# A change to a kernel

A Trainium2 kernel in Tile. Each change is traced through the code before it is run; then its result is given, and at the end why.

## The inputs

From the reference program:

~~~python
D_MODEL = 1024
BATCH = 1
SEQ = 256
DEPTH = 2
N_MIXERS = 2
N_LAYERS_A = (DEPTH + 1) // 2
N_LAYERS_B = DEPTH // 2
D_FF = 2752
FFN_HALF = 0.5
ROPE_THETA = 500000.0
ROT_FRAC = 4
Q_BLOCK = 128
EPS = 1e-6
N_MOD = 9
A_HEADS = 16
A_HEAD_DIM = 64
A_KV_DIM = 64
IDX_HEADS = 8
IDX_DIM = 64
TOPK_MAX = 256
A_Q = A_HEADS * A_HEAD_DIM
A_IN = A_Q + 2 * A_KV_DIM + IDX_HEADS * IDX_DIM + IDX_DIM + IDX_HEADS
B_HEADS = 8
B_HEAD_DIM = 64
B_V_DIM = 2 * B_HEAD_DIM
B_QK = 2 * B_HEADS * B_HEAD_DIM
B_IN = 2 * B_QK + B_HEADS * B_V_DIM
kernel_name = "hybrid_dsa_diffattn_macaron_adaln"
_drawn_inputs = setup_inputs
def setup_inputs(seed: int = 0) -> dict:
    key = jax.random.key(seed)
    ks = jax.random.split(key, 18)
    f32 = jnp.float32
    def nrm(k, shape, fan_in, scale=1.0):
        return jax.random.normal(k, shape, f32) * (scale * fan_in ** -0.5)
    x = jax.random.normal(ks[0], (BATCH, SEQ, D_MODEL), f32)
    c = jax.random.normal(ks[1], (BATCH, D_MODEL), f32)
    offsets = jax.random.randint(ks[2], (BATCH, 1), 0, 1024, dtype=jnp.int32)
    positions = offsets + jnp.arange(SEQ, dtype=jnp.int32)[None, :]
    return {
        "x": x,
        "c": c,
        "positions": positions,
        "ada_w": nrm(ks[3], (DEPTH, D_MODEL, N_MOD * D_MODEL), D_MODEL, 0.5),
        "ada_b": 0.02 * jax.random.normal(ks[4], (DEPTH, N_MOD * D_MODEL), f32),
        "pre_norm": 1.0 + 0.05 * jax.random.normal(ks[5], (DEPTH, 3, D_MODEL), f32),
        "post_norm": 1.0 + 0.05 * jax.random.normal(ks[6], (DEPTH, 3, D_MODEL), f32),
        "ffn_w_gate": nrm(ks[7], (DEPTH, 2, D_MODEL, D_FF), D_MODEL),
        "ffn_w_up": nrm(ks[8], (DEPTH, 2, D_MODEL, D_FF), D_MODEL),
        "ffn_w_down": nrm(ks[9], (DEPTH, 2, D_FF, D_MODEL), D_FF),
        "dsa_w_in": nrm(ks[10], (N_LAYERS_A, D_MODEL, A_IN), D_MODEL),
        "dsa_w_out": nrm(ks[11], (N_LAYERS_A, A_HEADS * A_KV_DIM, D_MODEL), A_HEADS * A_KV_DIM),
        "diff_w_in": nrm(ks[12], (N_LAYERS_B, D_MODEL, B_IN), D_MODEL),
        "diff_w_out": nrm(ks[13], (N_LAYERS_B, B_HEADS * B_V_DIM, D_MODEL), B_HEADS * B_V_DIM),
        "diff_lambda": 0.1 * jax.random.normal(ks[14], (N_LAYERS_B, 4, B_HEAD_DIM), f32),
        "diff_subln": 1.0 + 0.05 * jax.random.normal(ks[15], (N_LAYERS_B, B_V_DIM), f32),
    }
def setup_inputs(seed=0):
    import zlib
    import numpy as np
    out = dict(_drawn_inputs(seed))
    spreads = {}
    factors = {}
    for name, (base, spread) in spreads.items():
        noise = np.random.default_rng([zlib.crc32(name.encode()), seed]).standard_normal(out[name].shape)
        drawn = base * np.exp(spread * noise) if base else spread * noise
        out[name] = __import__('jax').numpy.asarray(drawn.astype(out[name].dtype))
    for name, factor in factors.items():
        out[name] = (out[name] * factor).astype(out[name].dtype)
    return out
~~~

## The kernel

This version passes the check below. Parts that the changes do not touch are left out, as marked.

~~~python
import math
from contextlib import ExitStack
import concourse.bass as bass
import concourse.tile as tile
from concourse import mybir
from concourse._compat import with_exitstack
F32 = mybir.dt.float32
F32R = mybir.dt.float32r
I32 = mybir.dt.int32
AF = mybir.ActivationFunctionType
OP = mybir.AluOpType
AX = mybir.AxisListType
PSUM = bass.MemoryType.PSUM
D = 1024
DFF = 2752
EPS = 1e-6
EPS_COL = 0.032
INV_FREQ = [500000.0 ** (-i / 16.0) for i in range(0, 16, 2)]
NEG = -1e30
LAM_INIT = 0.8 - 0.6 * math.exp(-0.3 * 1)
HALF = 480
JOINT = [[960, 512], [1472, 512], [1984, 512], [2496, 256]]
LAG = 5
WBUFS = 7
RAWBUFS = 5
URGENT = 300
LAGX = 2
LAGN = 3
FDEL = [1, 3]
SETUP = [54, 60]
APRI = 0
TPRI = [200, 200]
BGSTART = [29, 2, 0, 0, 0, 4]
BGEND = [2, 2, 6, 5, 6, 0]
PEJ = [3, 2, 2, 3]
PIECES = [(i * 256, 256) for i in range(4)]
BIGBUFS = 11
MODBUFS = 5
BGCUM = [20, 24, 40, 55, 60, 64]
def bcast_rows(ap, n):
    return bass.AP(tensor=ap.tensor, offset=ap.offset, ap=[[0, 128], [1, n]])
@with_exitstack
def trunk(ctx, tc, x, c, positions, ada_w, ada_b, pre_norm, post_norm, ffn_w_gate, ffn_w_up,
          ffn_w_down, dsa_w_in, dsa_w_out, diff_w_in, diff_w_out, diff_lambda, diff_subln, out):
    nc = tc.nc
    consts = ctx.enter_context(tc.tile_pool(name="consts", bufs=1))
    wpool = ctx.enter_context(tc.tile_pool(name="wpool", bufs=WBUFS))
    rawp = ctx.enter_context(tc.tile_pool(name="rawp", bufs=RAWBUFS))
    actp = ctx.enter_context(tc.tile_pool(name="actp", bufs=1))
    tmpp = ctx.enter_context(tc.tile_pool(name="tmpp", bufs=4))
    small = ctx.enter_context(tc.tile_pool(name="small", bufs=2))
    psum = ctx.enter_context(tc.tile_pool(name="psum", bufs=1, space=PSUM))
    def urgent():
        return tc.high_priority(offset=URGENT)
    def tmp(name, shape=(128, 1024), dt=F32):
        return tmpp.tile(list(shape), dt, name=name, tag="tmp")
    def big(name, shape, dt=F32):
        return actp.tile(list(shape), dt, name=name, tag="big", bufs=BIGBUFS)
    def acc_tile(name):
        return psum.tile([128, 2, 512], F32, name=name, tag="acc", bufs=2)
    def tr_tile(name):
        return psum.tile([128, 4, 128], F32, name=name, tag="tr", bufs=2)
    def s_tile(name):
        return psum.tile([128, 4, 128], F32, name=name, tag="sc", bufs=2)
    def half(hf):
        return slice(hf * 512, (hf + 1) * 512)
    def flat(t):
        return t.rearrange("p a b -> p (a b)")
    HT = consts.tile([128, 2, 2, 8, 128], F32R, name="HT")
    crow = consts.tile([128, 8], F32, name="crow")
    nc.sync.dma_start(crow, c.rearrange("o (p j) -> (o p) j", j=8))
    X = []
    for t in range(2):
        xt = consts.tile([128, D + 2], F32, name=f"x{t}")
        nc.vector.memset(xt[:, D:D + 2], EPS_COL)
        X.append(xt)
    epsc = consts.tile([128, 1], F32, name="epsc")
    nc.vector.memset(epsc, EPS)
    jp = tmp("jp", (128, 128), I32)
    nc.gpsimd.iota(jp, pattern=[[1, 128]], base=0, channel_multiplier=-1)
    ident = consts.tile([128, 128], F32, name="ident")
    nc.vector.tensor_scalar(ident, jp, 0.0, None, op0=OP.is_equal)
    negc = consts.tile([128, 256], F32, name="negc")
    nc.vector.memset(negc[:, 0:128], 0.0)
    nc.vector.tensor_scalar(negc[:, 128:256], jp, 0.0, -NEG, op0=OP.is_gt, op1=OP.mult)
    ones = consts.tile([128, 128], F32, name="ones")
    nc.vector.memset(ones, 1.0)
    onesr = consts.tile([128, 128], F32R, name="onesr")
    nc.vector.tensor_copy(onesr, ones)
    mhalf = consts.tile([128, 8], F32, name="mhalf")
    nc.vector.memset(mhalf, -0.5)
    scond = consts.tile([128, 8], F32, name="scond")
    nc.scalar.activation(scond, crow, AF.Silu)
    cos2 = consts.tile([128, 2, 16], F32, name="cos2")
    sin2 = consts.tile([128, 2, 16], F32, name="sin2")
    lamneg = consts.tile([128, 1], F32, name="lamneg")
    sublnc = consts.tile([128, 1], F32, name="sublnc")
    def setup_rope():
        pi = small.tile([128, 2], I32, name="pi", bufs=1)
        nc.sync.dma_start(pi, positions.rearrange("o (t p) -> p (o t)", p=128))
        pf = small.tile([128, 2], F32, name="pf", bufs=1)
        nc.vector.tensor_copy(pf, pi)
        invf = small.tile([128, 8], F32, name="invf", bufs=1)
        for i in range(8):
            nc.vector.memset(invf[:, i:i + 1], INV_FREQ[i])
        ang = small.tile([128, 2, 8], F32, name="ang", bufs=1)
        for t in range(2):
            nc.vector.tensor_scalar(ang[:, t, :], invf, pf[:, t:t + 1], None, op0=OP.mult)
        kk = small.tile([128, 2, 8], F32, name="kk", bufs=1)
        magic = 12582912.0
        nc.vector.tensor_scalar(kk, ang, 1.0 / (2 * math.pi), magic, op0=OP.mult, op1=OP.add)
        nc.vector.tensor_scalar(kk, kk, magic, None, op0=OP.subtract)
        c1 = 6.28125
        c2 = math.floor((2 * math.pi - c1) * 2 ** 19) / 2 ** 19
        c3 = 2 * math.pi - c1 - c2
        for cc in (c1, c2, c3):
            nc.vector.scalar_tensor_tensor(ang, kk, -cc, ang, op0=OP.mult, op1=OP.add)
        nc.vector.tensor_scalar(ang, ang, math.pi, -math.pi, op0=OP.min, op1=OP.max)
        an = small.tile([128, 2, 8], F32, name="an", bufs=1)
# ... lines 120 to 126 left out
    def setup_diff():
        lb = small.tile([128, 4, 64], F32, name="lb", bufs=1)
        nc.sync.dma_start(lb.rearrange("p a b -> p (a b)"), bcast_rows(diff_lambda, 256))
        pr = small.tile([128, 2, 64], F32, name="lpr", bufs=1)
        nc.vector.tensor_tensor(pr, lb[:, 0:4:2, :], lb[:, 1:4:2, :], op=OP.mult)
        sm = small.tile([128, 2], F32, name="lsm", bufs=1)
        nc.vector.tensor_reduce(sm, pr, AX.X, OP.add)
        nc.scalar.activation(sm, sm, AF.Exp)
        nc.vector.tensor_tensor(lamneg, sm[:, 1:2], sm[:, 0:1], op=OP.subtract)
        nc.vector.tensor_scalar(lamneg, lamneg, -LAM_INIT, None, op0=OP.add)
        nc.sync.dma_start(sublnc, diff_subln.rearrange("o d -> d o"))
        nc.vector.tensor_scalar(sublnc, sublnc, 1.0 - LAM_INIT, None, op0=OP.mult)
    blocks = []
    block_of = []
    def add_matrix(w, k_tot, c0, n, r0=0):
        for k0 in range(0, k_tot, 256):
            rows = min(256, k_tot - k0)
            for j in range((rows + 127) // 128):
                block_of.append((len(blocks), j))
            blocks.append((w, r0 + k0, rows, c0, n, False))
    def add_joint(w, c0, n):
        rows = 128 * 1024 // n
        for k0 in range(0, D, rows):
            block_of.append((len(blocks), 0))
            blocks.append((w, k0, rows, c0, n, True))
    def add_ffn(l, s):
        gate, up, down = ffn_w_gate[l, s], ffn_w_up[l, s], ffn_w_down[l, s]
        if (l, s) == (0, 0):
            for k0 in range(0, D, 256):
                b = len(blocks)
                block_of.extend([(b, 0), (b + 1, 0), (b, 1), (b + 1, 1)])
                blocks.append((gate, k0, 256, 0, 2 * HALF, False))
                blocks.append((up, k0, 256, 0, HALF, False))
            add_matrix(up, D, HALF, HALF)
        else:
            add_matrix(gate, D, 0, 2 * HALF)
            add_matrix(up, D, 0, 2 * HALF)
        for c0, n in JOINT:
            add_joint(gate, c0, n)
            add_joint(up, c0, n)
        add_matrix(down, 2 * HALF, 0, D)
        add_matrix(down, DFF - 2 * HALF, 0, D, r0=2 * HALF)
# ... lines 169 to 179 left out
    W = {}
    def halves_of(raw, hl):
        nc.scalar.copy(hl[0], raw)
        nc.vector.tensor_tensor(hl[1], raw, hl[0].bitcast(F32), op=OP.subtract)
    def make_block(b):
        w, k0, rows, c0, n, joint = blocks[b]
        src = w[k0:k0 + rows, c0:c0 + n]
        if joint:
            raw = rawp.tile([128, rows // 128, n], F32, name="raw", tag="raw")
            nc.sync.dma_start(raw, src.rearrange("(j p) n -> p j n", p=128))
            hl = wpool.tile([128, 2, rows // 128, n], F32R, name="wj", tag="whl")
            halves_of(raw, (hl[:, 0], hl[:, 1]))
            return [hl]
        raw = rawp.tile([128, 2, 1024], F32, name="raw", tag="raw")
        full = rows // 128
        rest = rows - full * 128
        nc.sync.dma_start(raw[:, 0:full, 0:n], src[0:full * 128].rearrange("(j p) n -> p j n", p=128))
        if rest:
            for p in (0, 64):
                nc.sync.dma_start(raw[p:p + 64, full, 0:n], src[full * 128:rows])
        made = []
        for j in range(full + (1 if rest else 0)):
            r = 128 if j < full else rest
            hl = wpool.tile([128, 2, 1024], F32R, name="whl", tag="whl")
            nc.scalar.copy(hl[:, 0, 0:n], raw[:, j, 0:n])
            nc.vector.tensor_tensor(hl[0:r, 1, 0:n], raw[0:r, j, 0:n], hl[0:r, 0, 0:n].bitcast(F32), op=OP.subtract)
            made.append(hl)
        return made
    def weight(i):
        b, j = block_of[i]
        if b not in W:
            W[b] = make_block(b)
        return W[b][j]
    pos = [0, 0]
    def mm(t, acc, a_hl, k, halves, first, last, rows=128):
        w = weight(pos[t])
        pos[t] += 1
        hi = a_hl[0:rows, 0, k, :]
        lo = a_hl[:, 1, k, :]
        seq = []
        if rows == 128:
            steps = ((hi, 0, 128), (hi, 1, 128), (lo, 0, 128))
        else:
            steps = ((a_hl[:, 0, k, :], 0, 128), (hi, 1, rows))
        for lhs, part, r in steps:
            c0 = 0
            for hf, n in enumerate(halves):
                seq.append((hf, lhs, w[0:r, part, c0:c0 + n], n))
                c0 += n
        if last:
            seq.sort(key=lambda m: m[0])
        seen = set()
        for i, (hf, lhs, rhs, n) in enumerate(seq):
            nc.tensor.matmul(acc[:, hf, 0:n], lhs, rhs, start=(first and hf not in seen),
                             stop=(last and i % 3 == 2))
            seen.add(hf)
    def mm_joint(acc, k0, n, first, last):
        w = weight(pos[0])
        pos[0] += 1
        pos[1] += 1
        kt = 1024 // n
        nb = n // 128
        a = acc.rearrange("p a (b m) -> p (a b) m", m=256)
        for j in range(kt):
            for b in range(nb):
                for i, (wp, hp) in enumerate(((0, 0), (0, 1), (1, 0))):
                    nc.tensor.matmul(a[:, b, :], w[:, wp, j, b * 128:(b + 1) * 128], HT[:, :, hp, k0 + j, :],
                                     start=(first and j == 0 and i == 0 and b % 2 == 0),
                                     stop=(last and j == kt - 1 and i == 2), skip_group_check=True)
    MOD = {}
    def mod_tile(n, name):
        MOD.setdefault(n, {})[name] = t = consts.tile([128, D], F32, name=name, tag="mod", bufs=MODBUFS)
        return t
    def ada_items(n, part):
        l, s = divmod(n, 3)
        c0 = (3 * s + part) * D
        box = {}
        def begin():
            box["a"] = a = mod_tile(n, ("sh", "g", "pg")[part])
            nc.gpsimd.memset(a, 0.0)
            nc.sync.dma_start(a[0:1, :], ada_b[l:l + 1, c0:c0 + 1024])
        def go(i):
            raw = rawp.tile([128, 2, 1024], F32, name="araw", tag="raw")
            nc.sync.dma_start(raw, ada_w[l, :, c0:c0 + 1024].rearrange("(p j) n -> p j n", j=8)[:, 2 * i:2 * i + 2, :])
            a = box["a"]
            with tc.high_priority(offset=APRI):
                for j in range(2):
                    nc.vector.scalar_tensor_tensor(a, raw[:, j, :], scond[:, 2 * i + j:2 * i + j + 1], a,
                                                   op0=OP.mult, op1=OP.add)
        def end():
            a = box["a"]
            hl = rawp.tile([128, 2, 1024], F32R, name="ahl", tag="raw")
            if part:
                pb = tmp("pnb")
                nc.sync.dma_start(pb, bcast_rows((post_norm if part == 2 else pre_norm)[l, s], D))
            nc.scalar.copy(hl[:, 0, :], a)
            nc.vector.tensor_tensor(hl[:, 1, :], a, hl[:, 0, :].bitcast(F32), op=OP.subtract)
            m = a
            for hf in range(2):
                sl = half(hf)
                ps = tr_tile("ps_m")
                nc.tensor.matmul(flat(ps), onesr, hl[:, 0, sl], start=True, stop=False)
                nc.tensor.matmul(flat(ps), onesr, hl[:, 1, sl], start=False, stop=True)
                if part == 0:
                    nc.scalar.copy(m[:, sl], flat(ps))
                elif part == 1:
                    nc.vector.scalar_tensor_tensor(m[:, sl], flat(ps), 1.0, pb[:, sl], op0=OP.add, op1=OP.mult)
                else:
                    nc.vector.scalar_tensor_tensor(m[:, sl], flat(ps), 1.0 if s == 1 else 0.5, pb[:, sl],
                                                   op0=OP.mult, op1=OP.mult)
        def item(i):
            if i == 0:
                begin()
            go(i)
            if i == 3:
                end()
# ... lines 296 to 317 left out
        ps = flat(tr_tile("ps_mod0"))[:, 0:2 * n]
# ... lines 319 to 330 left out
        nc.tensor.matmul(ps, ones, flat(a), start=False, stop=True)
        nc.vector.scalar_tensor_tensor(m["g"][:, c], ps[:, n:2 * n], 1.0, pn, op0=OP.add, op1=OP.mult)
        nc.scalar.copy(m["sh"][:, c], ps[:, 0:n])
    def rstd_of(ss, n, name):
        r = small.tile([128, 8], F32, name=name, tag="rstd", bufs=4)
        nc.vector.tensor_scalar(r[:, 0:n], ss, EPS, None, op0=OP.add)
        nc.gpsimd.tensor_tensor(r[:, 0:n], r[:, 0:n], mhalf[:, 0:n], op=OP.pow)
        return r
    def split(dst, part, src, rows=128):
        nc.scalar.copy(dst[0:rows, 0, part, :], src)
        nc.vector.tensor_tensor(dst[0:rows, 1, part, :], src, dst[0:rows, 0, part, :].bitcast(F32),
                                op=OP.subtract)
    def normed(t):
        xt = X[t]
        ss = small.tile([128, 2], F32, name="ss", tag="ss", bufs=4)
        r = small.tile([128, 1], F32, name="rstd", tag="rstd1", bufs=4)
        for hf, w in enumerate((512, 513)):
            junk = tmp("junk", (128, 513))
            nc.scalar.activation(junk[:, 0:w], xt[:, hf * 512:hf * 512 + w], AF.Square, scale=1.0 / 32,
                                 accum_out=ss[:, hf:hf + 1])
        nc.scalar.activation(r, ss[:, 0:1], AF.Identity, bias=ss[:, 1:2])
        nc.gpsimd.tensor_tensor(r, r, mhalf[:, 0:1], op=OP.pow)
        return r, HT[:, t]
    def modulated(n, t, r, hT, k0, m):
        c = slice(k0 * 128, (k0 + m) * 128)
        h = tmp("h", (128, m * 128))
        nc.vector.tensor_tensor(h, X[t][:, c], MOD[n]["g"][:, c], op=OP.mult)
        nc.vector.scalar_tensor_tensor(h, h, r, MOD[n]["sh"][:, c], op0=OP.mult, op1=OP.add)
        ps = tr_tile("ps_x")
        for j in range(m):
            nc.tensor.transpose(ps[:, j, :], h[:, j * 128:(j + 1) * 128], ident)
        split(hT, slice(k0, k0 + m), ps[:, 0:m, :])
    FIRST = {}
# ... lines 364 to 376 left out
    def prenorm(t, n):
        r, hT = normed(t)
        for q in range(2):
            modulated(n, t, r, hT, 4 * q, 4)
        return hT
    def transposed(hT, src, q, scale=None):
        ps = tr_tile("ps_a")
        for j in range(4):
            k = 4 * q + j
            nc.tensor.transpose(ps[:, j, :], src[:, k * 128:(k + 1) * 128], ident)
        if scale is None:
            split(hT, slice(4 * q, 4 * q + 4), ps)
        else:
            c = slice(4 * q, 4 * q + 4)
            nc.scalar.activation(hT[:, 0, c, :], ps, AF.Copy, scale=scale)
            nc.vector.scalar_tensor_tensor(hT[:, 1, c, :], ps, scale, hT[:, 0, c, :].bitcast(F32),
                                           op0=OP.mult, op1=OP.subtract)
    def postnorm(t, y, n, last=False):
        ss = small.tile([128, 2], F32, name="ssy", tag="ssy", bufs=4)
        r = small.tile([128, 1], F32, name="rstdy", tag="rstd1", bufs=4)
        u = tmp("u")
        for hf in range(2):
# ... lines 399 to 404 left out
        for hf in range(2):
            nc.vector.tensor_tensor(u[:, half(hf)], y[:, hf, :], MOD[n]["pg"][:, half(hf)], op=OP.mult)
        for hf in range(2):
            h = half(hf)
            nc.vector.scalar_tensor_tensor(X[t][:, h], u[:, h], r, X[t][:, h], op0=OP.mult, op1=OP.add)
            if last:
                nc.sync.dma_start(out[0, t * 128:(t + 1) * 128, h], X[t][:, h])
    def matmuls(t, acc, a_hl, halves, k_tiles=8):
        for k in range(k_tiles):
            yield
            mm(t, acc, a_hl, k, halves, k == 0, k == k_tiles - 1)
    JOINED = {}
    def ffn(t, n):
# ... lines 418 to 491 left out
        y = acc_tile("ydown")
        for k, (a, rows) in enumerate(acts):
            yield
            mm(t, y, a, 0, (512, 512), k == 0, k == len(acts) - 1, rows=rows)
        with urgent():
            postnorm(t, y, n, last=(n == 5))
    def rope(v, g, t):
        ab = tmp("rab", (128, 2, 16, 16))
        a, b = ab[:, 0], ab[:, 1]
        cs = cos2[:, t, None, :].to_broadcast([128, g, 16])
        s0 = sin2[:, t, None, 0:8].to_broadcast([128, g, 8])
        s1 = sin2[:, t, None, 8:16].to_broadcast([128, g, 8])
        nc.vector.tensor_tensor(a[:, 0:g, :], v[:, :, 0:16], cs, op=OP.mult)
        nc.vector.tensor_tensor(b[:, 0:g, 0:8], v[:, :, 8:16], s0, op=OP.mult)
        nc.vector.tensor_tensor(b[:, 0:g, 8:16], v[:, :, 0:8], s1, op=OP.mult)
        nc.vector.tensor_tensor(v[:, :, 0:16], a[:, 0:g, :], b[:, 0:g, :], op=OP.add)
    SH = {}
    def blocks_T(src, n, dst=None, hl=None):
        for q in range(0, n, 4):
            m = min(4, n - q)
            ps = tr_tile("ps_b")
            for j in range(m):
                nc.tensor.transpose(ps[:, j, :], src[:, (q + j) * 128:(q + j + 1) * 128], ident)
            if dst is not None:
                nc.scalar.copy(dst(q, m), ps[:, 0:m, :])
            if hl is not None:
                nc.scalar.copy(hl(0, q, m), ps[:, 0:m, :])
                nc.vector.tensor_tensor(hl(1, q, m), ps[:, 0:m, :], hl(0, q, m).bitcast(F32), op=OP.subtract)
    def product(out, lhs, rhs):
        if not isinstance(lhs, tuple):
            nc.tensor.matmul(out, lhs, rhs, start=True, stop=True)
            return
        for i, (a, b) in enumerate(((0, 0), (0, 1), (1, 0))):
            nc.tensor.matmul(out, lhs[a], rhs[b], start=(i == 0), stop=(i == 2), skip_group_check=True)
    def softmax(P, nk, S, negmask, mn, sums, h0):
        for i, si in enumerate(S):
            nc.vector.tensor_tensor_reduce(P[:, i, 0:nk], si, negmask, 1.0, 3.4e38, OP.add, OP.min,
                                           mn[:, h0 + i:h0 + i + 1])
        for i in range(len(S)):
            nc.scalar.activation(P[:, i, 0:nk], P[:, i, 0:nk], AF.Exp, bias=mn[:, h0 + i:h0 + i + 1], scale=-1.0,
                                 accum_out=sums[:, h0 + i:h0 + i + 1])
    def pipelined(n, stages):
        for i in range(n + len(stages) - 1):
            for d in range(len(stages) - 1, -1, -1):
                if stages[d] and 0 <= i - d < n:
                    stages[d](i - d)
    def dsa(t, n):
        with urgent():
            nk = 128 * (t + 1)
            nb = t + 1
            keys = slice(t * 128, (t + 1) * 128)
            hT = prenorm(t, n)
            if t == 0:
                SH["kk"] = small.tile([128, 2, 128], F32, name="kk32", bufs=1)
                SH["kkhl"] = big("kkhl", (128, 2, 2, 256), F32R)
                SH["v"] = small.tile([128, 2, 64], F32, name="vdsa", bufs=1)
            kk, kkhl, v = SH["kk"], SH["kkhl"], SH["v"]
        pa = acc_tile("projA")
        yield from matmuls(t, pa, hT, (384, 328))
        with urgent():
            A = tmp("pA", (128, 712))
            nc.scalar.copy(A[:, 0:384], pa[:, 0, 0:384])
            nc.scalar.copy(A[:, 384:712], pa[:, 1, 0:328])
            rope(A[:, 128:704].rearrange("p (g d) -> p g d", d=64), 9, t)
            rope(A[:, 0:64].rearrange("p (g d) -> p g d", d=64), 1, t)
            kd = tmp("kd", (128, 2, 2, 64))
            nc.vector.tensor_copy(kd[:, 0], A[:, None, 0:64].to_broadcast([128, 2, 64]))
            nc.vector.tensor_copy(kd[:, 1], A[:, None, 640:704].to_broadcast([128, 2, 64]))
            wi = small.tile([128, 8], F32, name="wi")
            nc.vector.tensor_scalar(wi, A[:, 704:712], 8 ** -0.5 * 64 ** -0.5, None, op0=OP.mult)
            nc.vector.tensor_copy(v[:, t, :], A[:, 64:128])
            kdf = kd.rearrange("p a b d -> p (a b d)")
            sw = big("score", (128, 3, 256))
            score, work, negbias = sw[:, 0, 0:nk], sw[:, 1, 0:nk], sw[:, 2, 0:nk]
            if t == 0:
                qiT = big("qi32", (128, 4, 128))
                qT = big("q32", (128, 8, 128))
                blocks_T(A[:, 128:640], 4, dst=lambda i, m: qiT[:, i:i + m, :])
                blocks_T(kdf, 2, dst=lambda i, m: kk[:, i:i + m, :], hl=lambda p, i, m: kkhl[:, p, i:i + m, keys])
            else:
                qiT = [big("qihl", (128, 2, 4, 128), F32R)]
                qT = [big("qhl", (128, 2, 4, 128), F32R) for _ in range(2)]
                blocks_T(A[:, 128:640], 4, hl=lambda p, i, m: qiT[0][:, p, i:i + m, :])
                blocks_T(kdf, 2, hl=lambda p, i, m: kkhl[:, p, i:i + m, keys])
            def qk(out, qt, which, h):
                p = slice(64 * (h % 2), 64 * (h % 2) + 64)
                b = h // 2
                if t == 0:
                    product(out, qt[p, b, :], kk[p, which, :])
                else:
                    product(out, (qt[b // 4][p, 0, b % 4, :], qt[b // 4][p, 1, b % 4, :]),
                            (kkhl[p, 0, which, :], kkhl[p, 1, which, :]))
            per = 512 // nk
            groups = []
            for g in range(0, 16, 2 * per):
                for par in range(2):
                    groups.append([g + par + 2 * j for j in range(per)])
            box = {}
            def logits(gi):
                S = flat(s_tile("dsaL"))
                for j, i in enumerate(groups[gi]):
                    qk(S[:, j * nk:(j + 1) * nk], qiT, 1, i)
                rl = big("relu", (128, 512))
                nc.scalar.activation(rl, S, AF.Relu)
                box[gi] = rl
            def score_up(gi):
                for j, i in enumerate(groups[gi]):
                    nc.vector.scalar_tensor_tensor(score, box[gi][:, j * nk:(j + 1) * nk], wi[:, i:i + 1],
                                                   score if i else negc[:, 256 - nk:256],
                                                   op0=OP.mult, op1=OP.add if i else OP.subtract)
            pipelined(2 * nb, [logits, score_up])
        with tc.high_priority(offset=TPRI[t]):
            m8 = small.tile([128, 8], F32, name="m8")
# ... lines 605 to 609 left out
            nc.vector.tensor_scalar(negbias, work, -2e38, -NEG, op0=OP.is_gt, op1=OP.mult)
            nc.vector.tensor_tensor(negbias, negbias, negc[:, 256 - nk:256], op=OP.add)
        qa = acc_tile("projQ")
        yield from matmuls(t, qa, hT, (512, 512))
        with urgent():
            q = tmp("q")
            for hf in range(2):
                nc.scalar.activation(q[:, half(hf)], qa[:, hf, :], AF.Copy, scale=-0.125)
            rope(q.rearrange("p (g d) -> p g d", d=64), 16, t)
            if t == 0:
                blocks_T(q, 8, dst=lambda i, m: qT[:, i:i + m, :])
            else:
                blocks_T(q, 8, hl=lambda p, i, m: qT[i // 4][:, p, 0:m, :])
            O = acc_tile("dsaO")
            sums = small.tile([128, 16], F32, name="sums")
            mn = small.tile([128, 16], F32, name="mn")
            upg = per // 2
            sb, pb, ptb = {}, {}, {}
            def heads_of(u):
                return groups[u // upg][2 * (u % upg):2 * (u % upg) + 2]
            def scores(u):
                g = u // upg
                if u % upg == 0:
                    sb[g] = flat(s_tile("dsaS"))
                    for j, h in enumerate(groups[g]):
                        qk(sb[g][:, j * nk:(j + 1) * nk], qT, 0, h)
            def soft(u):
                PP = big("PP", (128, 2, 512))
                P = PP[:, 0].rearrange("p (a b) -> p a b", b=256)
                j = 2 * (u % upg)
                softmax(P, nk, [sb[u // upg][:, (j + i) * nk:(j + i + 1) * nk] for i in range(2)], negbias, mn, sums,
                        2 * u)
                pb[u] = P, PP[:, 1].rearrange("p (a b) -> p a b", b=128)
            def turn(u):
                ps = tr_tile("ps_p")
                for i in range(2):
                    for b in range(nb):
                        nc.tensor.transpose(ps[:, i * nb + b, :], pb[u][0][:, i, b * 128:(b + 1) * 128], ident)
                PT = pb[u][1]
                nc.scalar.copy(PT[:, 0:2 * nb, :], ps[:, 0:2 * nb, :])
                ptb[u] = PT
            def values(u):
                for i, h in enumerate(heads_of(u)):
                    for b in range(nb):
                        nc.tensor.matmul(flat(O)[:, h * 64:(h + 1) * 64], ptb[u][:, i * nb + b, :], v[:, b, :],
                                         start=(b == 0), stop=(b == nb - 1), skip_group_check=True)
            rs = small.tile([128, 16], F32, name="rsd")
            o = tmp("o")
            oT = HT[:, t]
            def finish(u):
                if u % 4 < 3:
                    return
                hf = u // 4
                rv = rs[:, 8 * hf:8 * hf + 8].rearrange("p (g j c) -> p g j c", j=per, c=2)
                sv = sums[:, 8 * hf:8 * hf + 8].rearrange("p (g c j) -> p g c j", c=2, j=per)
                for c2 in range(2):
                    nc.vector.reciprocal(rv[:, :, :, c2], sv[:, :, c2, :])
                nc.vector.tensor_tensor(o[:, half(hf)].rearrange("p (h d) -> p h d", d=64),
                                        O[:, hf, :].rearrange("p (h d) -> p h d", d=64),
                                        rs[:, hf * 8:(hf + 1) * 8, None].to_broadcast([128, 8, 64]), op=OP.mult)
                transposed(oT, o, hf)
            pipelined(8, [scores, soft, turn, values] + [None] * FDEL[0] + [finish])
        y = acc_tile("ydsa")
        yield from matmuls(t, y, oT, (512, 512))
        with urgent():
            postnorm(t, y, n)
    def diff(t, n):
        with urgent():
            nk = 128 * (t + 1)
            nb = t + 1
            keys = slice(t * 128, (t + 1) * 128)
            hT = prenorm(t, n)
            if t == 0:
                SH["khl"] = [[big("diffk", (128, 4, 256), F32R) for _ in range(2)] for _ in range(2)]
                SH["kq"] = [big("diffkq", (128, 8, 128)) for _ in range(2)]
            kq, khl = SH["kq"], SH["khl"]
        ka = acc_tile("projK")
        yield from matmuls(t, ka, hT, (512, 512))
        with urgent():
            k = tmp("ksb")
            for hf in range(2):
                nc.scalar.copy(k[:, half(hf)], ka[:, hf, :])
            rope(k.rearrange("p (g d) -> p g d", d=64), 16, t)
            blocks_T(k, 8, dst=(lambda i, m: kq[0][:, i:i + m, :]) if t == 0 else None,
                     hl=lambda p, i, m: khl[p][i // 4][:, 0:m, keys])
        qa = acc_tile("projQd")
        yield from matmuls(t, qa, hT, (512, 512))
        with urgent():
            q = tmp("qd")
            for hf in range(2):
                nc.scalar.activation(q[:, half(hf)], qa[:, hf, :], AF.Copy, scale=-0.125)
            rope(q.rearrange("p (g d) -> p g d", d=64), 16, t)
            if t == 0:
                blocks_T(q, 8, dst=lambda i, m: kq[1][:, i:i + m, :])
            else:
                qT = [big("diffq", (128, 2, 4, 128), F32R) for _ in range(2)]
                blocks_T(q, 8, hl=lambda p, i, m: qT[i // 4][:, p, 0:m, :])
            def qk(out, cc, h):
                p = slice(64 * (h % 2), 64 * (h % 2) + 64)
                b = h // 2
                if t == 0:
                    product(out, kq[1][p, 4 * cc + b, :], kq[0][p, 4 * cc + b, :])
                else:
                    product(out, (qT[cc][p, 0, b, :], qT[cc][p, 1, b, :]), (khl[0][cc][p, b, :], khl[1][cc][p, b, :]))
            mn = small.tile([128, 16], F32, name="mn")
            sums = small.tile([128, 16], F32, name="sums")
            rs = small.tile([128, 16], F32, name="rsd")
            ss = small.tile([128, 8], F32, name="sso")
            per = 256 // nk
            order = []
            for g in range(0, 8, 2 * per):
                for par in range(2):
                    order += [g + par + 2 * j for j in range(per)]
            sb, pb, ptb = {}, {}, {}
            def scores(u):
                if u % per == 0:
                    sb[u // per] = flat(s_tile("diffS"))
                    for j in range(per):
                        for cc in range(2):
                            a = (2 * j + cc) * nk
                            qk(sb[u // per][:, a:a + nk], cc, order[u + j])
            def soft(u):
                h = order[u]
                P = big("Pd", (128, 2, 256))
                S = sb[u // per]
                j = u % per
                softmax(P, nk, [S[:, (2 * j + cc) * nk:(2 * j + cc + 1) * nk] for cc in range(2)],
                        negc[:, 256 - nk:256], mn, sums, 2 * h)
                pb[u] = P
            def blend(u):
                h = order[u]
                P = pb[u]
                f = rs[:, h:h + 1]
                nc.vector.reciprocal(f, sums[:, 2 * h + 1:2 * h + 2])
                nc.vector.tensor_scalar(f, f, sums[:, 2 * h:2 * h + 1], lamneg, op0=OP.mult, op1=OP.mult)
                nc.vector.scalar_tensor_tensor(P[:, 0, 0:nk], P[:, 1, 0:nk], f, P[:, 0, 0:nk],
                                               op0=OP.mult, op1=OP.add)
            together = 4 // nb
            PT = [big("PTd", (128, 8, 128)) for _ in range(nb)]
            tb = {}
            def turn(u):
                if u % together == 0:
                    tb[0] = tr_tile("ps_p")
                p0 = nb * (u % together)
                for b in range(nb):
                    nc.tensor.transpose(tb[0][:, p0 + b, :], pb[u][:, 0, b * 128:(b + 1) * 128], ident)
                if u % together == together - 1:
                    a = nb * (u + 1) - 4
                    nc.scalar.copy(PT[a // 8][:, a % 8:a % 8 + 4, :], tb[0])
            pipelined(8, [scores, soft, blend, turn])
        va = acc_tile("projV")
        yield from matmuls(t, va, hT, (512, 512))
        with urgent():
            SH["v", t] = big("diffv", (128, 1024))
            for hf in range(2):
                nc.scalar.copy(SH["v", t][:, half(hf)], va[:, hf, :])
            O = acc_tile("diffO")
            Of = flat(O)
            def values(u):
                h = order[u]
                for b in range(nb):
                    a = nb * u + b
                    nc.tensor.matmul(Of[:, h * 128:(h + 1) * 128], PT[a // 8][:, a % 8, :],
                                     SH["v", b][:, h * 128:(h + 1) * 128], start=(b == 0), stop=(b == nb - 1),
                                     skip_group_check=True)
            o = tmp("od")
            oT = HT[:, t]
            def finish(u):
# ... lines 778 to 781 left out
                e = small.tile([128, 4], F32, name="epss")
# ... lines 783 to 792 left out
                transposed(oT, o, hf, scale=sublnc[:, 0:1])
            pipelined(8, [values] + [None] * FDEL[1] + [finish])
        y = acc_tile("ydiff")
        yield from matmuls(t, y, oT, (512, 512))
        with urgent():
            postnorm(t, y, n)
    SUB = [ffn, dsa, ffn, ffn, diff, ffn]
    FSTEP = 16 + 2 * sum(8 * w // 1024 for _, w in JOINT) + (2 * HALF + 127) // 128 + (DFF - 2 * HALF) // 128
    NSTEP = [FSTEP + 8, 24, FSTEP, FSTEP, 32, FSTEP]
    ENDS = [sum(NSTEP[:n + 1]) for n in range(6)]
    bg = []
    made = [0]
    CUM = [0] + BGCUM
    def stream(t):
        for n in range(6):
            yield from SUB[n](t, n)
    def background():
        p = max(pos)
        n = min(i for i in range(6) if p <= ENDS[i])
        i = p - (ENDS[n] - NSTEP[n])
        while later and p >= later[0][0]:
            later.pop(0)[1]()
        i0 = BGSTART[n]
        part = min(1.0, max(0.0, (i - i0) / (NSTEP[n] - BGEND[n] - i0)))
        want = CUM[n] + math.ceil(part * (CUM[n + 1] - CUM[n]))
        while made[0] < want:
            bg[made[0]]()
            made[0] += 1
# ... lines 821 to 829 left out
    def lag():
        left = min(e - pos[0] for e in ENDS if e >= pos[0])
        return LAG + (LAGX if left < LAGN else 0)
    waits = False
    while alive[0] or alive[1]:
        t = 0 if alive[0] and not waits and (pos[0] - pos[1] < lag() or not alive[1]) else 1
        waits = False
        if alive[t]:
            try:
                waits = next(gens[t]) == "wait"
            except StopIteration:
                alive[t] = False
        background()
_INS = ['x', 'c', 'positions', 'ada_w', 'ada_b', 'pre_norm', 'post_norm', 'ffn_w_gate', 'ffn_w_up',
        'ffn_w_down', 'dsa_w_in', 'dsa_w_out', 'diff_w_in', 'diff_w_out', 'diff_lambda', 'diff_subln']
def kernel(**inputs):
    import numpy as _np
    import concourse.bacc as _bacc
    from concourse.bass_utils import run_bass_kernel_spmd as _run
    nc = _bacc.Bacc("TRN2", target_bir_lowering=False, num_devices=1)
    arrays, args = {}, []
    for name in _INS:
        a = _np.ascontiguousarray(inputs[name])
        arrays[f"in_{name}_dram"] = a
        args.append(nc.dram_tensor(f"in_{name}_dram", a.shape, mybir.dt.from_np(a.dtype), kind="ExternalInput").ap())
    args.append(nc.dram_tensor("out_0_dram", (1, 256, 1024), F32, kind="ExternalOutput").ap())
# ... lines 856 to 860 left out
~~~

## The check

Each version is built for the chip and then run in the instruction-level simulator with its race detector on. The run must end, and the outputs must be finite and agree with the reference within bounds. A version can fail by a data race, a semaphore race, a deadlock, NaN or inf, wrong values, a read of memory that it has not written, or a refusal by the build. The simulator fills memory that was never written with NaN and refuses most reads of bytes that still belong to an earlier tile. Tile gives a tile its slot at its first write; tiles of one tag take their slots in the order in which the code first writes them, while other ready work may be reordered; a deadlock over slots is found when the kernel is built.

## Change 1, to the kernel above

~~~diff
--- before.py
+++ after.py
@@ -203,6 +203,8 @@
             hl = wpool.tile([128, 2, 1024], F32R, name="whl", tag="whl")
             nc.scalar.copy(hl[:, 0, 0:n], raw[:, j, 0:n])
             nc.vector.tensor_tensor(hl[0:r, 1, 0:n], raw[0:r, j, 0:n], hl[0:r, 0, 0:n].bitcast(F32), op=OP.subtract)
+            if r < 128:
+                nc.gpsimd.memset(hl[r:128, 1, 0:n].bitcast(F32), 0.0)
             made.append(hl)
         return made
     def weight(i):
@@ -214,24 +216,23 @@
     def mm(t, acc, a_hl, k, halves, first, last, rows=128):
         w = weight(pos[t])
         pos[t] += 1
-        hi = a_hl[0:rows, 0, k, :]
+        hi = a_hl[:, 0, k, :]
         lo = a_hl[:, 1, k, :]
         seq = []
+        steps = [(hi, 0), (hi, 1)]
         if rows == 128:
-            steps = ((hi, 0, 128), (hi, 1, 128), (lo, 0, 128))
-        else:
-            steps = ((a_hl[:, 0, k, :], 0, 128), (hi, 1, rows))
-        for lhs, part, r in steps:
+            steps.append((lo, 0))
+        for lhs, part in steps:
             c0 = 0
             for hf, n in enumerate(halves):
-                seq.append((hf, lhs, w[0:r, part, c0:c0 + n], n))
+                seq.append((hf, lhs, w[:, part, c0:c0 + n], n))
                 c0 += n
         if last:
             seq.sort(key=lambda m: m[0])
         seen = set()
         for i, (hf, lhs, rhs, n) in enumerate(seq):
             nc.tensor.matmul(acc[:, hf, 0:n], lhs, rhs, start=(first and hf not in seen),
-                             stop=(last and i % 3 == 2))
+                             stop=(last and i % len(steps) == len(steps) - 1))
             seen.add(hf)
     def mm_joint(acc, k0, n, first, last):
         w = weight(pos[0])
@@ -542,8 +543,8 @@
             keys = slice(t * 128, (t + 1) * 128)
             hT = prenorm(t, n)
             if t == 0:
-                SH["kk"] = small.tile([128, 2, 128], F32, name="kk32", bufs=1)
-                SH["kkhl"] = big("kkhl", (128, 2, 2, 256), F32R)
+                SH["kk"] = small.tile([128, 2, 2, 128], F32, name="kk32", bufs=1)
+                SH["kkhl"] = [big("kkhl", (128, 2, 2, 256), F32R) for _ in range(2)]
                 SH["v"] = small.tile([128, 2, 64], F32, name="vdsa", bufs=1)
             kk, kkhl, v = SH["kk"], SH["kkhl"], SH["v"]
         pa = acc_tile("projA")
@@ -554,43 +555,44 @@
             nc.scalar.copy(A[:, 384:712], pa[:, 1, 0:328])
             rope(A[:, 128:704].rearrange("p (g d) -> p g d", d=64), 9, t)
             rope(A[:, 0:64].rearrange("p (g d) -> p g d", d=64), 1, t)
-            kd = tmp("kd", (128, 2, 2, 64))
-            nc.vector.tensor_copy(kd[:, 0], A[:, None, 0:64].to_broadcast([128, 2, 64]))
-            nc.vector.tensor_copy(kd[:, 1], A[:, None, 640:704].to_broadcast([128, 2, 64]))
+            kd = tmp("kd", (128, 2, 4, 64))
+            nc.gpsimd.memset(kd[:, :, 1:3, :], 0.0)
+            nc.vector.tensor_copy(kd[:, 0, 0:4:3, :], A[:, None, 0:64].to_broadcast([128, 2, 64]))
+            nc.vector.tensor_copy(kd[:, 1, 0:4:3, :], A[:, None, 640:704].to_broadcast([128, 2, 64]))
             wi = small.tile([128, 8], F32, name="wi")
             nc.vector.tensor_scalar(wi, A[:, 704:712], 8 ** -0.5 * 64 ** -0.5, None, op0=OP.mult)
             nc.vector.tensor_copy(v[:, t, :], A[:, 64:128])
-            kdf = kd.rearrange("p a b d -> p (a b d)")
+            def keys_T(which):
+                blocks_T(kd[:, which].rearrange("p b d -> p (b d)"), 2,
+                         dst=(lambda i, m: kk[:, which]) if t == 0 else None,
+                         hl=lambda p, i, m: kkhl[which][:, p, :, keys])
             sw = big("score", (128, 3, 256))
             score, work, negbias = sw[:, 0, 0:nk], sw[:, 1, 0:nk], sw[:, 2, 0:nk]
             if t == 0:
                 qiT = big("qi32", (128, 4, 128))
                 qT = big("q32", (128, 8, 128))
                 blocks_T(A[:, 128:640], 4, dst=lambda i, m: qiT[:, i:i + m, :])
-                blocks_T(kdf, 2, dst=lambda i, m: kk[:, i:i + m, :], hl=lambda p, i, m: kkhl[:, p, i:i + m, keys])
+                keys_T(1)
+                keys_T(0)
             else:
                 qiT = [big("qihl", (128, 2, 4, 128), F32R)]
                 qT = [big("qhl", (128, 2, 4, 128), F32R) for _ in range(2)]
                 blocks_T(A[:, 128:640], 4, hl=lambda p, i, m: qiT[0][:, p, i:i + m, :])
-                blocks_T(kdf, 2, hl=lambda p, i, m: kkhl[:, p, i:i + m, keys])
-            def qk(out, qt, which, h):
-                p = slice(64 * (h % 2), 64 * (h % 2) + 64)
-                b = h // 2
+                keys_T(1)
+                keys_T(0)
+            def qk(out, qt, which, b):
                 if t == 0:
-                    product(out, qt[p, b, :], kk[p, which, :])
+                    product(out, qt[:, b, :], flat(kk[:, which]))
                 else:
-                    product(out, (qt[b // 4][p, 0, b % 4, :], qt[b // 4][p, 1, b % 4, :]),
-                            (kkhl[p, 0, which, :], kkhl[p, 1, which, :]))
+                    product(out, (qt[b // 4][:, 0, b % 4, :], qt[b // 4][:, 1, b % 4, :]),
+                            (flat(kkhl[which][:, 0]), flat(kkhl[which][:, 1])))
             per = 512 // nk
-            groups = []
-            for g in range(0, 16, 2 * per):
-                for par in range(2):
-                    groups.append([g + par + 2 * j for j in range(per)])
+            groups = [list(range(g, g + per)) for g in range(0, 16, per)]
             box = {}
             def logits(gi):
                 S = flat(s_tile("dsaL"))
-                for j, i in enumerate(groups[gi]):
-                    qk(S[:, j * nk:(j + 1) * nk], qiT, 1, i)
+                for j in range(0, per, 2):
+                    qk(S[:, j * nk:(j + 2) * nk], qiT, 1, groups[gi][j] // 2)
                 rl = big("relu", (128, 512))
                 nc.scalar.activation(rl, S, AF.Relu)
                 box[gi] = rl
@@ -631,8 +633,8 @@
                 g = u // upg
                 if u % upg == 0:
                     sb[g] = flat(s_tile("dsaS"))
-                    for j, h in enumerate(groups[g]):
-                        qk(sb[g][:, j * nk:(j + 1) * nk], qT, 0, h)
+                    for j in range(0, per, 2):
+                        qk(sb[g][:, j * nk:(j + 2) * nk], qT, 0, groups[g][j] // 2)
             def soft(u):
                 PP = big("PP", (128, 2, 512))
                 P = PP[:, 0].rearrange("p (a b) -> p a b", b=256)
@@ -660,10 +662,7 @@
                 if u % 4 < 3:
                     return
                 hf = u // 4
-                rv = rs[:, 8 * hf:8 * hf + 8].rearrange("p (g j c) -> p g j c", j=per, c=2)
-                sv = sums[:, 8 * hf:8 * hf + 8].rearrange("p (g c j) -> p g c j", c=2, j=per)
-                for c2 in range(2):
-                    nc.vector.reciprocal(rv[:, :, :, c2], sv[:, :, c2, :])
+                nc.vector.reciprocal(rs[:, 8 * hf:8 * hf + 8], sums[:, 8 * hf:8 * hf + 8])
                 nc.vector.tensor_tensor(o[:, half(hf)].rearrange("p (h d) -> p h d", d=64),
                                         O[:, hf, :].rearrange("p (h d) -> p h d", d=64),
                                         rs[:, hf * 8:(hf + 1) * 8, None].to_broadcast([128, 8, 64]), op=OP.mult)
@@ -681,7 +680,14 @@
             hT = prenorm(t, n)
             if t == 0:
                 SH["khl"] = [[big("diffk", (128, 4, 256), F32R) for _ in range(2)] for _ in range(2)]
-                SH["kq"] = [big("diffkq", (128, 8, 128)) for _ in range(2)]
+                SH["kq"] = big("diffkq", (128, 8, 128))
+                qP = [big("diffq", (128, 8, 128)) for _ in range(2)]
+            else:
+                qP = [[big("diffq", (128, 2, 4, 128), F32R) for _ in range(2)] for _ in range(2)]
+            for par in range(2):
+                z = slice(64 - 64 * par, 128 - 64 * par)
+                for qt in [qP[par]] if t == 0 else qP[par]:
+                    nc.gpsimd.memset(qt[z].bitcast(F32), 0.0)
             kq, khl = SH["kq"], SH["khl"]
         ka = acc_tile("projK")
         yield from matmuls(t, ka, hT, (512, 512))
@@ -690,7 +696,7 @@
             for hf in range(2):
                 nc.scalar.copy(k[:, half(hf)], ka[:, hf, :])
             rope(k.rearrange("p (g d) -> p g d", d=64), 16, t)
-            blocks_T(k, 8, dst=(lambda i, m: kq[0][:, i:i + m, :]) if t == 0 else None,
+            blocks_T(k, 8, dst=(lambda i, m: kq[:, i:i + m, :]) if t == 0 else None,
                      hl=lambda p, i, m: khl[p][i // 4][:, 0:m, keys])
         qa = acc_tile("projQd")
         yield from matmuls(t, qa, hT, (512, 512))
@@ -699,27 +705,31 @@
             for hf in range(2):
                 nc.scalar.activation(q[:, half(hf)], qa[:, hf, :], AF.Copy, scale=-0.125)
             rope(q.rearrange("p (g d) -> p g d", d=64), 16, t)
-            if t == 0:
-                blocks_T(q, 8, dst=lambda i, m: kq[1][:, i:i + m, :])
-            else:
-                qT = [big("diffq", (128, 2, 4, 128), F32R) for _ in range(2)]
-                blocks_T(q, 8, hl=lambda p, i, m: qT[i // 4][:, p, 0:m, :])
+            for cc in range(2):
+                ps = tr_tile("ps_b")
+                for j in range(4):
+                    nc.tensor.transpose(ps[:, j, :], q[:, (4 * cc + j) * 128:(4 * cc + j + 1) * 128], ident)
+                for par in range(2):
+                    z = slice(64 * par, 64 * par + 64)
+                    if t == 0:
+                        nc.scalar.copy(qP[par][z, 4 * cc:4 * cc + 4, :], ps[z])
+                    else:
+                        hi, lo = qP[par][cc][z, 0], qP[par][cc][z, 1]
+                        nc.scalar.copy(hi, ps[z])
+                        nc.vector.tensor_tensor(lo, ps[z], hi.bitcast(F32), op=OP.subtract)
             def qk(out, cc, h):
-                p = slice(64 * (h % 2), 64 * (h % 2) + 64)
-                b = h // 2
+                b, par = h // 2, h % 2
                 if t == 0:
-                    product(out, kq[1][p, 4 * cc + b, :], kq[0][p, 4 * cc + b, :])
+                    product(out, qP[par][:, 4 * cc + b, :], kq[:, 4 * cc + b, :])
                 else:
-                    product(out, (qT[cc][p, 0, b, :], qT[cc][p, 1, b, :]), (khl[0][cc][p, b, :], khl[1][cc][p, b, :]))
+                    qt = qP[par][cc]
+                    product(out, (qt[:, 0, b, :], qt[:, 1, b, :]), (khl[0][cc][:, b, :], khl[1][cc][:, b, :]))
             mn = small.tile([128, 16], F32, name="mn")
             sums = small.tile([128, 16], F32, name="sums")
             rs = small.tile([128, 16], F32, name="rsd")
             ss = small.tile([128, 8], F32, name="sso")
             per = 256 // nk
-            order = []
-            for g in range(0, 8, 2 * per):
-                for par in range(2):
-                    order += [g + par + 2 * j for j in range(per)]
+            order = list(range(8))
             sb, pb, ptb = {}, {}, {}
             def scores(u):
                 if u % per == 0:
~~~

### Trace

1. The diff in order.
 - `make_block`: a gpsimd memset of `hl[r:128, 1, 0:n]` (tag `whl`).
 - `mm`: all operands use 128 rows, and `stop` uses `len(steps)`.
 - `dsa` tiles: `kk32` goes from (128,2,128) to (128,2,2,128) in `small`; `kkhl` becomes two `big` tiles.
 - `dsa` keys: `kd` becomes (128,2,4,64) in `tmp`; `keys_T` is new.
 - `dsa` heads: `qk` does two heads per matmul into `sc` banks; `groups` runs in natural order; `finish` has one reciprocal.
 - `diff`: `kq` drops from two `big` tiles to one; `qP` is two `big` tiles at t=0 and four at t=1, zeroed by gpsimd at the start; q is copied by partition half; `order` is 0..7.

2. `make_block` and `mm`. Does the 64-row block stay right? `add_matrix(down, 960, ...)` has blocks of 256, 256, 256, 192, so `rest` is 64 once; 1792 is 7·256 and has none. Raw rows are loaded at p=0 and p=64, so `hl[:,0]` is written on 128 rows. `hl[:,1]` gets rows 0–63 by subtraction and 64–127 by memset. The left operand `a_hl[:,0,k,:]` was already read on 128 rows; rows 64–127 now meet zeros in part 1. The short act is the eighth of 22, so `last` has three steps and stops at i=2 and i=5. This closes on values. The memset goes through `.bitcast(F32)` on SBUF, which GpSimd may write; zero is exact in either view.

3. `dsa` keys. `0:4:3` selects indices 0 and 3, and the memset fills 1 and 2, so every element of `kd` is written. Block 0 transposes to k over rows 0–63 with zeros below; block 1 gives zeros, then k. At t=0 `flat(kk[:, which])` is 256 wide and the output is 2·128. At t=1 `flat(kkhl[which][:,0])` is 512 wide, one bank. Keys 0:128 of `kkhl` come from t=0 through `hl`, which `keys_T` always passes. Widths and first writes close.

4. `dsa` groups. At t=0, `per`=4: groups [0..3], [4..7], and so on; j=0 and 2 use blocks 0 and 1. At t=1, `per`=2: group 3 is [6,7], block 3. Index heads 0–7 are covered by `2 * nb` groups. Head 0 starts the score from `negc`. `softmax` writes sums at `2*u`, now head order, so the plain reciprocal matches `rs`. The t=0 matmuls sharing a bank are single-shot, so a cleared bit loses nothing; at t=1 one three-part group fills a bank. Closed.

5. Does the larger `kk32` fit? Bytes per partition:
 - `consts` without `mod`: HT 16384; X 2·4104 = 8208; negc 1024; ident, ones, onesr 1536; cos2, sin2 256; crow, mhalf, scond 96; epsc, lamneg, sublnc 12. Sum 27516.
 - `mod` 5·4096 = 20480.
 - `whl` 7·8192 = 57344; `raw` 5·8192 = 40960; `tmp` 4·4096 = 16384; `big` 11·4096 = 45056.
 - Running total 207740.
 - `small`: rope tiles 240; lb, lpr, lsm 1544; rstd, ss, rstd1, ssy 208; kk32 now 2·2·128·4 = 2048; vdsa 512; wi, m8 128; sums, mn, rsd 384; sso 64; epss 32. Sum 5160.
 - Total 212900 unpadded.

 The Trainium skill's SBUF page gives 224 KiB active less 16 KiB of descriptor scratch, about 208 KiB, or 212992. Only 92 bytes remain before padding.

6. Does rounding each slot to 32 bytes per partition matter? X grows by 48; epsc, lamneg and sublnc by 84; pi, pf and lsm by 72; rstd1 by 112; ss and ssy by 192; epss by 32. That is 540 more: 213440, over the limit by 448. Before the change `kk32` was 1024, giving 212416, which fits with 576 spare, so the count agrees with a kernel that built. Tiles in left-out lines can only add to it. No pool loses a slot or a size: the removed `kq` tile was one of eleven fixed `big` slots and frees no bytes. The added 1024 exceeds the spare. This is a refusal for space, subject to the page's "about" on the limit.

7. `diff` values. At t=0 `qP[par]` holds q on its own half and zeros on the other, so a 128-row product with `kq` keeps one head. At t=1, `qP[par][cc][z, 0]` matches `ps[z]`, shape [64,4,128]. Zeroed halves and copied halves are disjoint and together cover the tile. Starts are 0 and 64, and the subtract has one PSUM input. Values close.

8. Do eleven `big` slots suffice in `diff`? Slots go at first write.
 - t=0 start: memsets take two for `qP`.
 - With `LAG`=5 and 17 steps left, `lag()` is 5 when t=0 takes its sixteenth step at base+15, so t=1 stands at base+11 or beyond. It has therefore run its own start, and its memsets hold four more: six.
 - After t=0's K projection: `kq` one, `khl` four: eleven.
 - `pipelined` at t=0 runs `scores(0)`, then `soft(0)`, whose `Pd` is a twelfth.

9. Can any of the eleven be freed first? `kq` and both t=0 `qP` are read until `scores(6)`. `scores(4)` needs a third `sc` tile, and there are two; the first is freed by `soft`, which waits for `Pd`. `khl` and t=1's `qP` are read by t=1's `qk`, later in `sc` order. None can be released, so this is a slot cycle, on every schedule because first writes keep code order. Earlier, four `khl`, two `kq` and one to four working tiles fitted; the early zeroing of four tiles is what removes the room.

10. Weighing. Arithmetic, shapes and first writes hold. Two faults remain, both met in the build. The pools' space is needed before any slot can be handed out, so the overflow of about 448 bytes comes before the slot cycle of step 9. The cycle is the firmer deduction, since the space figure rests on the 208 KiB limit and 32-byte rounding; if the space were granted, the forecast would be the deadlock. The forecast is a refusal by the build for lack of SBUF, with the `big` deadlock behind it.

Verdict before the run: the build refuses it (chance of passing: 3 in 100).

### Result

The version was refused by the build.

~~~text
ValueError: Not enough space for pool "small" with 5.3125 kb per partition, max_allocated=0 in MemoryType.SB. There was 4.84375 kb per partition left
  Pool allocated at kernel.py:51
  line 867, in kernel: trunk(tc, *args)
~~~

## Trying a fix

Steps 5 and 6 found this: "small" wants 5.3125 kb, 5440 bytes, against 4960 left, 480 short (448 estimated); `kk32` grew by 1024. Steps 8 and 9 found the slot cycle behind it. Delayed zeroing alone still brings t=1 to twelve in written order at `soft(3)`, so `Pd` moves too.

~~~diff
--- before.py
+++ after.py
@@ -544,5 +544,5 @@
             hT = prenorm(t, n)
             if t == 0:
-                SH["kk"] = small.tile([128, 2, 2, 128], F32, name="kk32", bufs=1)
+                SH["kk"] = big("kk32", (128, 2, 2, 128))
                 SH["kkhl"] = [big("kkhl", (128, 2, 2, 256), F32R) for _ in range(2)]
                 SH["v"] = small.tile([128, 2, 64], F32, name="vdsa", bufs=1)
@@ -682,11 +682,4 @@
                 SH["khl"] = [[big("diffk", (128, 4, 256), F32R) for _ in range(2)] for _ in range(2)]
                 SH["kq"] = big("diffkq", (128, 8, 128))
-                qP = [big("diffq", (128, 8, 128)) for _ in range(2)]
-            else:
-                qP = [[big("diffq", (128, 2, 4, 128), F32R) for _ in range(2)] for _ in range(2)]
-            for par in range(2):
-                z = slice(64 - 64 * par, 128 - 64 * par)
-                for qt in [qP[par]] if t == 0 else qP[par]:
-                    nc.gpsimd.memset(qt[z].bitcast(F32), 0.0)
             kq, khl = SH["kq"], SH["khl"]
         ka = acc_tile("projK")
@@ -702,4 +695,12 @@
         yield from matmuls(t, qa, hT, (512, 512))
         with urgent():
+            if t == 0:
+                qP = [big("diffq", (128, 8, 128)) for _ in range(2)]
+            else:
+                qP = [[big("diffq", (128, 2, 4, 128), F32R) for _ in range(2)] for _ in range(2)]
+            for par in range(2):
+                z = slice(64 - 64 * par, 128 - 64 * par)
+                for qt in [qP[par]] if t == 0 else qP[par]:
+                    nc.gpsimd.memset(qt[z].bitcast(F32), 0.0)
             q = tmp("qd")
             for hf in range(2):
@@ -741,5 +742,5 @@
             def soft(u):
                 h = order[u]
-                P = big("Pd", (128, 2, 256))
+                P = tmp("Pd", (128, 2, 256))
                 S = sb[u // per]
                 j = u % per
~~~

"small" falls by 2048 bytes to 3392, within 4960, and no other pool grows. In `diff`, t=0 peaks at eight `big` tiles: four `khl`, `kq`, two `qP`, one `PTd`. At t=1, four `khl`, four `qP` and two `PTd` make ten. `dsa` with `kk32` stays near nine of eleven. `Pd` holds two of four `tmp` slots, with no yield meanwhile. Left-out lines and the build's view of the F32 memsets into F32R tiles remain the risk. Chance of passing: 77 in 100.

The patched version passed the check.

The pass confirms that the pools and the eleven `big` slots now suffice, in the simulator and not on a chip. It does not show that the slot cycle was real or that each hunk was needed; none was tested alone. The patch cures the fault and keeps the full-row products. It gives up zeroing `qP` before the K projection, and `Pd` now shares the `tmp` slots. The try's slot counts rest on the printed lines, and tiles in the left-out lines could not be counted.

## Why change 1 failed

The deciding rule is the space limit: all slots of all SBUF pools open at the same time must fit together in a partition. The Trainium skill's SBUF page gives 224 KiB less 16 KiB of DMA-descriptor scratch. Before the change the smaller `kk32` left 544 bytes to spare. The patch draws on slots that are already reserved: `kk32` keeps its new shape in one of the `big` slots.

On a chip. The build refuses this version, so no program exists and nothing reaches a chip.

The trace in hindsight. Steps 5 and 6 decided it, with the real cause. Step 6's "over the limit by 448" is false: 5440 − 4960 = 480. Its "576 spare" is then 544. Its padded tiles make `small` 5160 + 408 = 5568, against 5440 reported, so its tally of that pool is at least 128 bytes too high. Step 5 counts four slots of the tag `rstd`, which pad to 4·32 = 128 bytes, but no printed line calls `rstd_of`; if no left-out line calls it either, those slots account for the 128 bytes and the rounding is not at fault. The pools before it come to 207872 padded, which with the 4960 left makes 212832, so the 212992 limit is 160 bytes too high. The two errors nearly cancel.

The result settles that space is refused first. The `big` cycle of steps 8 and 9 was never met in a run. The patched version zeroes `qP` after the Q projection and holds `Pd` in `tmp`, so the twelve tiles of step 8 no longer meet; its pass agrees with that deduction without proving it.

To carry over. When a change enlarges the largest tile of a tag, or adds a tag or slots, add the slots of every pool open at the same time in padded bytes per partition and compare the growth with what is left after the DMA scratch is taken off.
